# Forget-gate projection folded into the K/V weight group of the projection phase, with the gate accumulator moved into a weight buffer and small retiming in the norm phase

A Trainium2 kernel in raw Bass, reviewed for correctness before it was run.

## The reference

~~~python
import jax, jax.numpy as jnp
from jax import lax
import numpy as np
D_MODEL = 1024
BATCH = 1
SEQ = 2048
DEPTH = 1
CHUNK = 64
HEAD_DIM = 64
FOX_HEADS = 8
SWA_HEADS = 8
SWA_KV_HEADS = 2
WINDOW = 128
WINDOW_CHUNKS = WINDOW // CHUNK
Q_BLOCK = 128
FOX_WIDTH = FOX_HEADS * HEAD_DIM
SWA_WIDTH = SWA_HEADS * HEAD_DIM
SWA_KV_WIDTH = SWA_KV_HEADS * HEAD_DIM
SPLIT_SIZES = (FOX_WIDTH, FOX_WIDTH, FOX_WIDTH, FOX_HEADS, FOX_WIDTH,
               SWA_WIDTH, SWA_KV_WIDTH, SWA_KV_WIDTH, SWA_WIDTH,
               D_MODEL, D_MODEL)
D_IN = sum(SPLIT_SIZES)
EPS = 1e-6
NEG_INF = -1e30
kernel_name = "hybrid_fox_swa_gated_block"
def _rms_norm(x, g):
    xf = x.astype(jnp.float32)
    y = xf * lax.rsqrt(jnp.mean(xf * xf, axis=-1, keepdims=True) + EPS)
    return (y * g.astype(jnp.float32)).astype(x.dtype)
def _fox_attention(q, k, v, log_f):
    B, S, H, Dh = q.shape
    F = jnp.transpose(jnp.cumsum(log_f, axis=1), (0, 2, 1))
    scale = Dh ** -0.5
    outs = []
    for blk in range(S // Q_BLOCK):
        qs = blk * Q_BLOCK
        qe = qs + Q_BLOCK
        logits = jnp.einsum('bqhd,bkhd->bhqk', q[:, qs:qe], k[:, :qe]).astype(jnp.float32) * scale
        logits = logits + F[:, :, qs:qe, None] - F[:, :, None, :qe]
        causal = (qs + jnp.arange(Q_BLOCK))[:, None] >= jnp.arange(qe)[None, :]
        logits = jnp.where(causal, logits, NEG_INF)
        p = jax.nn.softmax(logits, axis=-1).astype(v.dtype)
        outs.append(jnp.einsum('bhqk,bkhd->bqhd', p, v[:, :qe]))
    return jnp.concatenate(outs, axis=1)
def _swa_attention(q, k, v, sinks):
    B, S, H, Dh = q.shape
    KVH = k.shape[2]
    G = H // KVH
    NC = S // CHUNK
    WK = WINDOW_CHUNKS * CHUNK
    qc = q.reshape(B, NC, CHUNK, KVH, G, Dh)
    def band(t):
        tc = t.reshape(B, NC, CHUNK, KVH, Dh)
        tp = jnp.pad(tc, ((0, 0), (WINDOW_CHUNKS - 1, 0), (0, 0), (0, 0), (0, 0)))
        return jnp.concatenate([tp[:, w:w + NC] for w in range(WINDOW_CHUNKS)], axis=2)
    kb, vb = band(k), band(v)
    logits = jnp.einsum('bcqhgd,bcshd->bchgqs', qc, kb).astype(jnp.float32) * (Dh ** -0.5)
    slopes = (2.0 ** (-8.0 * jnp.arange(1, H + 1, dtype=jnp.float32) / H)).reshape(KVH, G)
    qi = jnp.arange(CHUNK)[:, None]
    kj = jnp.arange(WK)[None, :]
    dist = jnp.abs((WINDOW_CHUNKS - 1) * CHUNK + qi - kj).astype(jnp.float32)
    logits = logits - slopes[:, :, None, None] * dist
    key_chunk = jnp.arange(NC)[:, None] - (WINDOW_CHUNKS - 1) + (jnp.arange(WK) // CHUNK)[None, :]
    valid = key_chunk >= 0
    logits = jnp.where(valid[None, :, None, None, None, :], logits, NEG_INF)
    sink = jnp.broadcast_to(sinks.astype(jnp.float32).reshape(KVH, G)[None, None, :, :, None, None],
                            logits.shape[:-1] + (1,))
    p = jax.nn.softmax(jnp.concatenate([logits, sink], axis=-1), axis=-1)[..., :WK]
    out = jnp.einsum('bchgqs,bcshd->bcqhgd', p.astype(v.dtype), vb)
    return out.reshape(B, S, H * Dh)
def setup_inputs(seed: int = 0) -> dict:
    key = jax.random.key(seed)
    ks = jax.random.split(key, 16)
    f32 = jnp.float32
    nrm = lambda k, shape, s: jax.random.normal(k, shape, f32) * s
    return {
        "x": nrm(ks[0], (BATCH, SEQ, D_MODEL), 1.0),
        "c": nrm(ks[1], (BATCH, D_MODEL), 1.0),
        "w_ada": nrm(ks[2], (DEPTH, D_MODEL, 3 * D_MODEL), 0.5 * D_MODEL ** -0.5),
        "b_ada": nrm(ks[3], (DEPTH, 3 * D_MODEL), 0.01),
        "norm_g": 1.0 + nrm(ks[4], (DEPTH, D_MODEL), 0.02),
        "w_in": nrm(ks[5], (DEPTH, D_MODEL, D_IN), D_MODEL ** -0.5),
        "b_forget": jax.random.uniform(ks[6], (DEPTH, FOX_HEADS), f32, 1.0, 4.0),
        "fox_q_g": 1.0 + nrm(ks[7], (DEPTH, HEAD_DIM), 0.02),
        "fox_k_g": 1.0 + nrm(ks[8], (DEPTH, HEAD_DIM), 0.02),
        "w_o_fox": nrm(ks[9], (DEPTH, FOX_WIDTH, D_MODEL), FOX_WIDTH ** -0.5),
        "swa_q_g": 1.0 + nrm(ks[10], (DEPTH, HEAD_DIM), 0.02),
        "swa_k_g": 1.0 + nrm(ks[11], (DEPTH, HEAD_DIM), 0.02),
        "swa_sinks": nrm(ks[12], (DEPTH, SWA_HEADS), 0.5),
        "w_o_swa": nrm(ks[13], (DEPTH, SWA_WIDTH, D_MODEL), SWA_WIDTH ** -0.5),
        "w_out": nrm(ks[14], (DEPTH, D_MODEL, D_MODEL), D_MODEL ** -0.5),
    }
def reference(x, c, w_ada, b_ada, norm_g, w_in, b_forget, fox_q_g, fox_k_g, w_o_fox,
              swa_q_g, swa_k_g, swa_sinks, w_o_swa, w_out):
    B, S, D = x.shape
    offsets = [int(o) for o in np.cumsum(SPLIT_SIZES)[:-1]]
    for layer in range(DEPTH):
        ada = jax.nn.silu(c) @ w_ada[layer] + b_ada[layer]
        shift, scale, gate = jnp.split(ada, 3, axis=-1)
        h = _rms_norm(x, norm_g[layer]) * (1.0 + scale[:, None, :]) + shift[:, None, :]
        proj = h @ w_in[layer]
        (qa, ka, va, fa, za, qb, kb, vb, zb, ga, gb) = jnp.split(proj, offsets, axis=-1)
        qa = _rms_norm(qa.reshape(B, S, FOX_HEADS, HEAD_DIM), fox_q_g[layer])
        ka = _rms_norm(ka.reshape(B, S, FOX_HEADS, HEAD_DIM), fox_k_g[layer])
        va = va.reshape(B, S, FOX_HEADS, HEAD_DIM)
        log_f = jax.nn.log_sigmoid(fa.astype(jnp.float32) + b_forget[layer].astype(jnp.float32))
        ya = _fox_attention(qa, ka, va, log_f).reshape(B, S, FOX_WIDTH)
        ya = (ya * jax.nn.silu(za)) @ w_o_fox[layer]
        qb = _rms_norm(qb.reshape(B, S, SWA_HEADS, HEAD_DIM), swa_q_g[layer])
        kb = _rms_norm(kb.reshape(B, S, SWA_KV_HEADS, HEAD_DIM), swa_k_g[layer])
        vb = vb.reshape(B, S, SWA_KV_HEADS, HEAD_DIM)
        yb = _swa_attention(qb, kb, vb, swa_sinks[layer])
        yb = (yb * jax.nn.silu(zb)) @ w_o_swa[layer]
        merged = jax.nn.sigmoid(ga) * ya + jax.nn.sigmoid(gb) * yb
        x = x + gate[:, None, :] * (merged @ w_out[layer])
    return x
_drawn_inputs = setup_inputs
def setup_inputs(seed=0):
    import zlib
    import numpy as np
    out = dict(_drawn_inputs(seed))
    spreads = {}
    factors = {'b_ada': 8.0,
     'norm_g': 8.0,
     'fox_q_g': 8.0,
     'fox_k_g': 8.0,
     'swa_q_g': 8.0,
     'swa_k_g': 8.0,
     'swa_sinks': 8.0}
    for name, (base, spread) in spreads.items():
        noise = np.random.default_rng([zlib.crc32(name.encode()), seed]).standard_normal(out[name].shape)
        drawn = base * np.exp(spread * noise) if base else spread * noise
        out[name] = __import__('jax').numpy.asarray(drawn.astype(out[name].dtype))
    for name, factor in factors.items():
        out[name] = (out[name] * factor).astype(out[name].dtype)
    return out
~~~

## The kernel before

This version passed the check below.

Parts that the change does not touch are left out, as marked.

~~~python
from contextlib import ExitStack
import numpy as np
import concourse.bass as bass
from concourse import mybir
from concourse.alu_op_type import AluOpType as ALU
F32 = mybir.dt.float32
F32R = mybir.dt.float32r
ACT = mybir.ActivationFunctionType
AX = mybir.AxisListType
P = 128
D = 1024
S = 2048
KT = D // P
TT = S // P
HD = 64
FOX_H, SWA_H, KV_H = 8, 8, 2
FW, SW, KW = FOX_H * HD, SWA_H * HD, KV_H * HD
CHUNK = 64
COLS = 512
RAW = 4
EPS = 1e-6
NEG = -1e30
QK_SCALE = HD ** -0.5
C_Q, C_K, C_V, C_F = 0, FW, 2 * FW, 3 * FW
C_ZA = C_F + FOX_H
C_QB = C_ZA + FW
C_KB = C_QB + SW
C_VB = C_KB + KW
C_ZB = C_VB + KW
C_GA = C_ZB + SW
C_GB = C_GA + D
D_IN = C_GB + D
R_Q, R_K, R_QB, R_KB = 0, FW, 2 * FW, 2 * FW + SW
class Steps:
# ... lines 35 to 47 left out
    def end(self, iterations):
        assert self.local == self.per, (self.local, self.per)
        self.n = self.base + iterations * self.per
def identity(pool, tile, done):
    pool.memset(tile, 0.0).then_inc(done, 1)
    pool.wait_ge(done, 1)
    pool.affine_select(out=tile, in_=tile, compare_op=ALU.not_equal, fill=1.0, base=0,
                       pattern=[[-1, P]], channel_multiplier=1).then_inc(done, 1)
def condition_and_norm(nc, io, keep):
    ctx = ExitStack()
    sb = lambda name, shape, dt=F32: ctx.enter_context(nc.sbuf_tensor(name, shape, dt))
    sem = lambda name: ctx.enter_context(nc.semaphore(name))
    NADA = 2 * KT
    WR, XR = 3, 6
    PAIR = 2 * P
    NPAIR = S // PAIR
    k_dve = lambda b: 0 if b < NPAIR // 2 else 3 if b < NPAIR - 1 else KT // 2
    KA = 6
    with ctx:
        wada = [sb(f"wada{k}", [P, 2 * D]) for k in range(WR)]
        xin = [sb(f"xin{k}", [P, D]) for k in range(XR)]
        squares = sb("squares", [P, D])
        hf = [sb(f"hf{k}", [P, KT, PAIR]) for k in range(2)]
        c_raw, bias, ng = sb("c_raw", [P, KT]), sb("bias", [P, NADA]), sb("ng", [P, KT])
        acc, mulA = sb("acc", [P, NADA]), sb("mulA", [P, KT])
        ss, sd, rstd = sb("ss", [P, TT]), sb("sd", [P, TT]), sb("rstd", [P, TT])
        ps_x = [ctx.enter_context(nc.psum_tensor(f"ps_x{k}", [P, KT, PAIR], F32)) for k in range(2)]
# ... lines 75 to 87 left out
        def _(sp):
            with nc.allow_non_contiguous_dma(reason="columns of small vectors"):
                sp.dma_start(c_raw[:], io["c"].rearrange("a (k p) -> p (a k)", p=P)).then_inc(small_in, 16)
                sp.dma_start(bias[:], io["b_ada"][:, 0:2 * D].rearrange("a (k p) -> p (a k)", p=P)).then_inc(small_in, 16)
                sp.dma_start(ng[:], io["norm_g"].rearrange("a (k p) -> p (a k)", p=P)).then_inc(small_in, 16)
            for k in range(KT):
                if k >= WR:
                    sp.wait_ge(ada_mm, k - WR + 1)
                sp.dma_start(wada[k % WR][:], io["w_ada"][0, k * P:(k + 1) * P, 0:2 * D]).then_inc(wada_in[k % WR], 16)
        @block.gpsimd
        def _(pool):
            def load(t):
                if t >= XR:
                    pool.wait_ge(xt_done, t - XR + 1)
                if t < TT:
                    pool.dma_start(xin[t % XR][:], io["x"][0, t * P:(t + 1) * P, :]).then_inc(x_in[t % XR], 16)
            for t in range(XR):
                if t == 2:
# ... lines 106 to 110 left out
            for b in range(NPAIR):
                pool.wait_ge(hi_done, b + 1)
                tok = slice(b * PAIR, (b + 1) * PAIR)
                ks = slice(k_dve(b), KT)
                nc.gpsimd.tensor_tensor(keep["hTl"][:, ks, tok], hf[b % 2][:, ks, :], keep["hTh"][:, ks, tok].bitcast(F32),
                                        ALU.subtract).then_inc(lo_done, 1)
                for t in (XR + 2 * b + 4, XR + 2 * b + 5):
                    if t < TT:
                        load(t)
                if b == NPAIR - 3:
                    for k in range(RAW):
                        pool.dma_start(keep["wraw"][k][:], io["w_in"][0, k * P:(k + 1) * P, C_Q:C_Q + COLS]
                                       ).then_inc(keep["w_in"][k], 16)
        @block.tensor
        def _(pe):
            def flip(t):
                b = t // 2
                pe.wait_ge(xn_done, t + 1)
                if b >= 2 and t % 2 == 0:
                    pe.wait_ge(full_act, KA * (b - 1))
                    pe.wait_ge(full_dve, (KT - KA) * (b - 1))
                for k in range(KT):
                    mm = nc.tensor.transpose(ps_x[b % 2][:, k, t % 2 * P:(t % 2 + 1) * P],
                                             xin[t % XR][:, k * P:(k + 1) * P], keep["ident"][:])
                mm.then_inc(xt_done, 1)
            pe.wait_ge(siluc_done, 1)
            for k in range(KT):
                pe.wait_ge(wada_in[k % WR], 16 * (k // WR + 1))
                for n in range(0, 2 * D, 512):
                    mm = nc.tensor.matmul(ada_row[:, n:n + 512], keep["siluc"][:, k:k + 1], wada[k % WR][:, n:n + 512],
                                          start=k == 0, stop=k == KT - 1)
                mm.then_inc(ada_mm, 1)
                if k == KT // 2:
                    pe.wait_ge(id_done, 2)
# ... lines 145 to 148 left out
            for m in range(NADA):
                mm = nc.tensor.matmul(ada_cols[:, m:m + 1], row[:, m * P:(m + 1) * P], one[:], start=True, stop=True)
            mm.then_inc(cols_done, 1)
            pe.wait_ge(cols_read, 1)
            for t in range(2, TT):
                flip(t)
        @block.scalar
        def _(act):
            act.wait_ge(small_in, 48)
            nc.scalar.activation(keep["siluc"][:], c_raw[:], ACT.Silu).then_inc(siluc_done, 1)
            def root(t):
                act.wait_ge(var_done, t + 1)
                nc.scalar.activation(sd[:, t:t + 1], ss[:, t:t + 1], ACT.Sqrt).then_inc(sd_done, 1)
            def normalise(t):
                if t + 1 < TT:
                    root(t + 1)
                act.wait_ge(rstd_done, t + 1)
                nc.scalar.activation(xin[t % XR][:], xin[t % XR][:], ACT.Copy, scale=rstd[:, t:t + 1]).then_inc(xn_done, 1)
            root(0)
            for t in range(XR - 2):
                normalise(t)
            act.wait_ge(ada_mm, KT)
            nc.scalar.activation(row[:, 0:D], ada_row[:, 0:D], ACT.Copy).then_inc(row_act, 1)
            normalise(XR - 2)
            act.wait_ge(ab_ready, 1)
            for b in range(NPAIR):
# ... lines 175 to 177 left out
                if b >= 2 + NPAIR // 2:
                    act.wait_ge(lo_dve, b - 1 - NPAIR // 2)
                for k in range(KA):
                    nc.scalar.activation(hf[b % 2][:, k, :], ps_x[b % 2][:, k, :], ACT.Identity,
# ... lines 182 to 186 left out
        def _(dve):
# ... lines 188 to 215 left out
            for b in range(NPAIR):
# ... lines 217 to 220 left out
                if b >= 2 + NPAIR // 2:
                    dve.wait_ge(lo_dve, b - 1 - NPAIR // 2)
                for k in range(KA, KT):
                    nc.vector.tensor_scalar(hf[b % 2][:, k, :], ps_x[b % 2][:, k, :], mulA[:, k:k + 1], acc[:, k:k + 1],
# ... lines 225 to 228 left out
                dve.wait_ge(full_dve, (KT - KA) * (b + 1))
                nc.vector.tensor_copy(keep["hTh"][:, :, tok], hf[b % 2][:]).then_inc(hi_done, 1)
                if k_dve(b):
                    ks = slice(0, k_dve(b))
                    dve.wait_ge(hi_done, b + 1)
                    nc.vector.tensor_tensor(keep["hTl"][:, ks, tok], hf[b % 2][:, ks, :],
                                            keep["hTh"][:, ks, tok].bitcast(F32), ALU.subtract).then_inc(lo_dve, 1)
def project(nc, io, keep, dram):
    ctx = ExitStack()
    sb = lambda name, shape, dt=F32: ctx.enter_context(nc.sbuf_tensor(name, shape, dt))
    sem = lambda name: ctx.enter_context(nc.semaphore(name))
    hTh, hTl = keep["hTh"], keep["hTl"]
    BANKS, ST, WG = 4, 4, 2
    NT = S // COLS
    N_NORM, N_Z, N_G = 3, 2, 2 * D // COLS
    G_NORM = 0
    G_KV = G_NORM + N_NORM
    G_V = G_KV + 1
    G_Z = G_V + 1
    G_F = G_Z + N_Z
    G_G = G_F + 1
    T_F = TT * G_F
    T_G = T_F + NT
    with ctx:
        wraw = keep["wraw"]
        Wh, Wl = sb("Wh", [P, KT, COLS], F32R), sb("Wl", [P, KT, COLS], F32R)
        st = [sb(f"st{k}", [P, COLS]) for k in range(ST)]
        qn = [sb(f"qn{k}", [P, COLS]) for k in range(2)]
        qT = [sb(f"qT{k}", [P, COLS]) for k in range(2)]
        sq = sb("sq", [P, COLS])
        var, sd, rs = sb("var", [P, 2, FOX_H]), sb("nsd", [P, 2, FOX_H]), sb("nrs", [P, 2, FOX_H])
        gains = sb("gains", [P, 4, HD])
        bf, one = sb("bf", [FOX_H, 1]), sb("one", [FOX_H, 1])
        fl = sb("fl", [FOX_H, S])
        fu = [t[0:FOX_H, :] for t in (*qn, *qT)]
        wg = [sb(f"wg{k}", [P, D]) for k in range(WG)]
        gacc = sb("gacc", [1, D])
        bank = [ctx.enter_context(nc.psum_tensor(f"pj{k}", [P, COLS], F32)) for k in range(BANKS)]
        tbank = [ctx.enter_context(nc.psum_tensor(f"pt{k}", [P, 4, P], F32)) for k in range(2)]
        gbank = [ctx.enter_context(nc.psum_tensor(f"pg{k}", [P, 512], F32)) for k in range(2)]
        small_in, credits = sem("j_small"), sem("j_credits")
        w_in = keep["w_in"]
        w_hi, w_split, w_free = sem("j_whi"), sem("j_wsplit"), sem("j_wfree")
        mm_done, dve_free, act_free = sem("j_mm"), sem("j_dfree"), sem("j_afree")
        sq_done, var_done, sd_done, qn_done = sem("j_sq"), sem("j_var"), sem("j_sd"), sem("j_qn")
        qt_done, qT_done = sem("j_qt"), sem("j_qTd")
        qT_stored = [sem(f"j_qs{k}") for k in range(2)]
        st_dve, st_act = sem("j_std"), sem("j_sta")
        stored = [sem(f"j_st{k}") for k in range(ST)]
        sig_done, ln_done, f_done, f_stored = sem("j_sig"), sem("j_ln"), sem("j_f"), sem("j_fs")
        wg_in = [sem(f"j_wg{k}") for k in range(WG)]
        g_mm, g_acc, g_stored = sem("j_gmm"), sem("j_gacc"), sem("j_gs")
        gains_ready = sem("j_gains")
        act_steps, dve_steps = sem("j_act"), sem("j_dve")
        block = ctx.enter_context(nc.Block())
        def norm_loop(eng, body):
            with eng.Fori(0, N_NORM) as i:
                body(i)
        @block.gpsimd
        def _(pool):
            pool.sem_inc(w_split, RAW)
            def load(g, col0, k0=0):
                for k in range(k0, KT):
                    n = g * KT + k
                    pool.wait_ge(w_split, n + 1)
                    pool.dma_start(wraw[k % RAW][:], io["w_in"][0, k * P:(k + 1) * P, bass.ds(col0, COLS)]
                                   ).then_inc(w_in[k % RAW], 16)
            load(0, C_Q, RAW)
            load(1, C_K)
            load(2, C_QB)
            load(G_KV, C_KB)
            load(G_V, C_V)
            with pool.Fori(0, N_Z) as i:
                load(i + G_Z, i * (C_ZB - C_ZA) + C_ZA)
            load(G_F, C_F)
            with pool.Fori(0, N_G) as i:
                load(i + G_G, i * COLS + C_GA)
        @block.sync
        def _(sp):
            for n, name in enumerate(("fox_q_g", "fox_k_g", "swa_q_g", "swa_k_g")):
                sp.dma_start(gains[:, n, :], io[name].to_broadcast([P, HD])).then_inc(small_in, 16)
            with nc.allow_non_contiguous_dma(reason="columns of small vectors"):
                sp.dma_start(bf[:], io["b_forget"].rearrange("a h -> h a")).then_inc(small_in, 16)
            sp.dma_start(gacc[:], io["b_ada"][:, 2 * D:3 * D]).then_inc(small_in, 16)
            def store_norm(g, row0, heads):
                for t in range(TT):
                    sp.wait_ge(qT_done, g * TT + t + 2 + 1)
                    sp.dma_start(dram["qk"][bass.ds(row0, heads * HD), t * P:(t + 1) * P]
                                 .rearrange("(b p) n -> p b n", p=P),
                                 qT[t % 2][:, 0:heads * HD].rearrange("p (b n) -> p b n", n=P)
                                 ).then_inc(qT_stored[t % 2], 16)
            def load_gate(k0):
                for k in (k0, k0 + 1):
                    if k >= WG:
                        sp.wait_ge(g_mm, k - WG + 1)
                    sp.dma_start(wg[k % WG][:], io["w_ada"][0, k * P:(k + 1) * P, 2 * D:3 * D]).then_inc(wg_in[k % WG], 16)
            load_gate(0)
            with sp.Fori(0, N_NORM) as i:
                store_norm(i, i * COLS + R_Q, FOX_H)
            load_gate(2)
            for t in range(TT):
                sp.wait_ge(qT_done, N_NORM * TT + t + 2 + 1)
                sp.dma_start(dram["qk"][R_KB:R_KB + KW, t * P:(t + 1) * P], qT[t % 2][:, 0:P]).then_inc(qT_stored[t % 2], 16)
                sp.wait_ge(st_dve, t + 1)
                sp.dma_start(dram["v"][t * P:(t + 1) * P, FW:FW + KW], st[t % ST][:, 0:KW]).then_inc(stored[t % ST], 16)
            load_gate(4)
            for t in range(TT):
                sp.wait_ge(st_dve, TT + t + 1)
                sp.dma_start(dram["v"][t * P:(t + 1) * P, 0:FW], st[t % ST][:]).then_inc(stored[t % ST], 16)
            load_gate(6)
            with sp.Fori(0, N_Z) as i:
                for t in range(TT):
                    sp.wait_ge(st_dve, i * TT + (2 * TT + t + 1))
                    sp.dma_start(dram["z"][t * P:(t + 1) * P, bass.ds(i * COLS, COLS)], st[t % ST][:]).then_inc(stored[t % ST], 16)
            for b in range(NT):
                sp.wait_ge(f_done, b + 1)
                sp.dma_start(dram["f"][:, b * COLS:(b + 1) * COLS], fl[:, b * COLS:(b + 1) * COLS]).then_inc(f_stored, 16)
            sp.wait_ge(g_acc, D // 512)
            sp.dma_start(dram["gate"], gacc[:]).then_inc(g_stored, 16)
            with sp.Fori(0, N_G) as i:
                for t in range(TT):
                    m, b = t // NT, t % NT
                    sp.wait_ge(st_act, i * TT + (t + 1))
                    sp.dma_start(dram["g"][bass.ds(i * COLS + m * P, P), b * COLS:(b + 1) * COLS], st[t % ST][:]).then_inc(stored[t % ST], 16)
            sp.wait_ge(g_stored, 16)
            sp.wait_ge(f_stored, 16 * NT)
            for k in range(2):
                sp.wait_ge(qT_stored[k], 16 * (N_NORM + 1) * TT // 2 + 16)
            for k in range(ST):
                sp.wait_ge(stored[k], 16 * (2 + N_Z + N_G) * TT // ST)
        @block.tensor
        def _(pe):
            pe.sem_inc(w_free, KT - 1)
            pe.sem_inc(qt_done, 2)
            def three(out, a_hi, a_lo, b_hi, b_lo, first, last):
                nc.tensor.matmul(out, a_hi, b_hi, start=first, stop=False)
                nc.tensor.matmul(out, a_hi, b_lo, start=False, stop=False)
                return nc.tensor.matmul(out, a_lo, b_hi, start=False, stop=last)
            def tile(g, t, tiles, free_sem, free_at, operands, width):
                pe.wait_ge(free_sem, free_at)
                for k in range(KT):
# ... lines 370 to 372 left out
                    if t == tiles - 1 and k < KT - 1:
                        mm.then_inc(w_free, 1)
                mm.then_inc(mm_done, 1)
            def tokens_by_cols(t, width):
                tok = slice(t * P, (t + 1) * P)
                return lambda k: (hTh[:, k, tok], hTl[:, k, tok], Wh[:, k, 0:width], Wl[:, k, 0:width])
            def cols_by_tokens(m, b):
                c, tok = slice(m * P, (m + 1) * P), slice(b * COLS, (b + 1) * COLS)
                return lambda k: (Wh[:, k, c], Wl[:, k, c], hTh[:, k, tok], hTl[:, k, tok])
            def flip(g, t, heads):
                pe.wait_ge(qn_done, g * TT + t + 1)
                pe.wait_ge(qT_done, g * TT + t + 1)
                for b in range(heads * HD // P):
                    mm = nc.tensor.transpose(tbank[t % 2][:, b, :], qn[t % 2][:, b * P:(b + 1) * P], keep["ident"][:])
                mm.then_inc(qt_done, 1)
            def token_tile(g, t, width=COLS):
                tile(g, t, TT, dve_free, g * TT + t + 1, tokens_by_cols(t, width), width)
            def gate_tiles(k0):
                for k in (k0, k0 + 1):
                    pe.wait_ge(wg_in[k % WG], 16 * (k // WG + 1))
                    for n in range(D // 512):
                        mm = nc.tensor.matmul(gbank[n][0:1, :], keep["siluc"][:, k:k + 1], wg[k % WG][:, n * 512:(n + 1) * 512],
                                              start=k == 0, stop=k == KT - 1)
                    mm.then_inc(g_mm, 1)
            token_tile(0, 0)
            token_tile(0, 1)
            with pe.Fori(0, N_NORM) as i:
                for t in range(2, TT + 2):
                    token_tile(i + t // TT, t % TT)
                    flip(i, t - 2, FOX_H)
            gate_tiles(0)
            for t in range(2, TT):
                token_tile(G_KV, t, 2 * KW)
                flip(G_KV, t - 2, KV_H)
            gate_tiles(2)
            for t in range(TT):
                token_tile(G_V, t)
                if t < 2:
                    flip(G_KV, TT - 2 + t, KV_H)
            gate_tiles(4)
            with pe.Fori(0, N_Z) as i:
                for t in range(TT):
                    token_tile(i + G_Z, t)
            gate_tiles(6)
            pe.wait_ge(dve_free, T_F + BANKS)
            for t in range(NT):
                tile(G_F, t, NT, act_free, t + 1, cols_by_tokens(0, t), COLS)
            with pe.Fori(0, N_G) as i:
                for t in range(TT):
                    tile(i + G_G, t, TT, act_free, i * TT + (NT + t + 1), cols_by_tokens(t // NT, t % NT), COLS)
        @block.scalar
        def _(act):
            act.sem_inc(qT_done, 2)
            act.sem_inc(act_free, BANKS)
            act.sem_inc(qT_stored[0], 16)
            act.sem_inc(qT_stored[1], 16)
            def split_high(g, tiles_before, first=False):
                for k in range(KT):
                    act.wait_ge(w_in[k % RAW], g * (16 * KT // RAW) + 16 * (k // RAW + 1))
                    if k < KT - 1:
                        act.wait_ge(w_free, g * (KT - 1) + (k + 1))
                    elif not first:
                        act.wait_ge(mm_done, tiles_before)
                    nc.scalar.activation(Wh[:, k, :], wraw[k % RAW][:], ACT.Copy).then_inc(w_hi, 1)
            def squares(g, t, heads):
                w = heads * HD
                n = g * TT + t
                act.wait_ge(mm_done, n + 1)
                act.wait_ge(var_done, n + 1)
                nc.scalar.activation(sq[:, 0:w], bank[t % BANKS][:, 0:w], ACT.Square).then_inc(sq_done, 1)
                act.wait_ge(var_done, n + 2)
                nc.scalar.activation(sd[:, t % 2, 0:heads], var[:, t % 2, 0:heads], ACT.Sqrt).then_inc(sd_done, 1)
            def copy_out(g, t, heads):
                w = heads * HD
                act.wait_ge(qt_done, g * TT + t + 2 + 1)
                act.wait_ge(qT_stored[t % 2], g * (8 * TT) + 16 * (t // 2 + 1))
                nc.scalar.activation(qT[t % 2][:, 0:w], tbank[t % 2][:, 0:w // P, :].rearrange("p b n -> p (b n)"),
                                     ACT.Copy).then_inc(qT_done, 1)
            split_high(0, 0, first=True)
            squares(0, 0, FOX_H)
            squares(0, 1, FOX_H)
            with act.Fori(0, N_NORM) as i:
                for t in range(2, TT + 2):
                    if t == TT - 1:
                        split_high(i + 1, i * TT + TT)
                    squares(i + t // TT, t % TT, FOX_H)
                    copy_out(i, t - 2, FOX_H)
            for t in range(2, TT):
                if t == TT - 1:
                    split_high(G_V, G_V * TT)
                squares(G_KV, t, KV_H)
                copy_out(G_KV, t - 2, KV_H)
            copy_out(G_KV, TT - 2, KV_H)
            copy_out(G_KV, TT - 1, KV_H)
            split_high(G_Z, G_Z * TT)
            with act.Fori(0, N_Z) as i:
                for t in range(TT):
                    if t == TT - 1:
                        split_high(i + (G_Z + 1), i * TT + (G_Z + 1) * TT)
                    act.wait_ge(mm_done, i * TT + (G_Z * TT + t + 1))
                    act.wait_ge(stored[t % ST], i * (16 * TT // ST) + 16 * (2 * TT // ST + t // ST))
                    nc.scalar.activation(st[t % ST][:], bank[t % BANKS][:], ACT.Sigmoid).then_inc(sig_done, 1)
            steps = Steps(act, act_steps)
            act.wait_ge(small_in, 96)
            act.wait_ge(qt_done, G_V * TT + 2)
            for k in range(2):
                act.wait_ge(qT_stored[k], 16 * (G_V * TT // 2) + 16)
            for b in range(NT):
                cols = slice(b * COLS, (b + 1) * COLS)
                if b == NT - 1:
                    split_high(G_G, T_G)
                act.wait_ge(mm_done, T_F + b + 1)
                steps.did(nc.scalar.activation(fu[b], bank[b % BANKS][0:FOX_H, :], ACT.Identity, bias=bf[:, 0:1]))
                steps.settle(nc.scalar.activation(fl[:, cols], bank[b % BANKS][0:FOX_H, :], ACT.Abs, bias=bf[:, 0:1]))
                act.sem_inc(act_free, 1)
            steps.settle(nc.scalar.activation(fl[:], fl[:], ACT.Exp, scale=-1.0))
            nc.scalar.activation(fl[:], fl[:], ACT.Ln, bias=1.0).then_inc(ln_done, 1)
            def gate_group(i, another):
                for t in range(TT):
                    if another and t == TT - 1:
                        split_high(i + (G_G + 1), i * TT + (T_G + TT))
                    act.wait_ge(mm_done, i * TT + (T_G + t + 1))
                    act.wait_ge(stored[t % ST], i * (16 * TT // ST) + 16 * ((2 + N_Z) * TT // ST + t // ST))
                    nc.scalar.activation(st[t % ST][:], bank[t % BANKS][:], ACT.Sigmoid).then_inc(st_act, 1)
                    act.wait_ge(st_act, i * TT + (t + 1))
                    act.sem_inc(act_free, 1)
# ... lines 499 to 502 left out
        def _(dve):
            dve.sem_inc(dve_free, BANKS)
            dve.sem_inc(var_done, 1)
            steps = Steps(dve, dve_steps)
            def split_low(g):
                for k in range(KT):
                    n = g * KT + k
                    dve.wait_ge(w_hi, n + 1)
                    nc.vector.tensor_tensor(Wl[:, k, :], wraw[k % RAW][:], Wh[:, k, :].bitcast(F32),
                                            ALU.subtract).then_inc(w_split, 1)
            def normalise(g, t, heads, gain, copy_v):
                w, u = heads * HD, t % 2
                n = g * TT + t
                by_head = lambda ap: ap[:, 0:w].rearrange("p (h d) -> p h d", d=HD)
                dve.wait_ge(sq_done, n + 1)
                steps.settle(nc.vector.tensor_reduce(var[:, u, 0:heads], by_head(sq), AX.X, ALU.add))
                nc.vector.tensor_scalar(var[:, u, 0:heads], var[:, u, 0:heads], 1.0 / HD, EPS, ALU.mult, ALU.add
                                        ).then_inc(var_done, 1)
                if copy_v:
                    if t >= ST:
                        dve.wait_ge(stored[t % ST], 16 * (t // ST))
                    nc.vector.tensor_copy(st[t % ST][:, 0:KW], bank[t % BANKS][:, KW:2 * KW]).then_inc(st_dve, 1)
                dve.wait_ge(sd_done, n + 1)
                steps.settle(nc.vector.reciprocal(rs[:, u, 0:heads], sd[:, u, 0:heads]))
                dve.wait_ge(qt_done, n + 1)
                nc.vector.tensor_tensor(by_head(qn[u]), by_head(bank[t % BANKS]),
                                        rs[:, u, 0:heads].unsqueeze(2).to_broadcast([P, heads, HD]), ALU.mult
                                        ).then_inc(dve_free, 1)
                dve.wait_ge(dve_free, n + 1 + BANKS)
                nc.vector.tensor_tensor(by_head(qn[u]), by_head(qn[u]),
                                        gains[:, bass.ds(gain, 1), :].to_broadcast([P, heads, HD]), ALU.mult
                                        ).then_inc(qn_done, 1)
            split_low(0)
            dve.wait_ge(small_in, 96)
            for n in (0, 2):
                nc.vector.tensor_scalar(gains[:, n, :], gains[:, n, :], QK_SCALE, None, ALU.mult).then_inc(gains_ready, 1)
            dve.wait_ge(gains_ready, 2)
            normalise(0, 0, FOX_H, 0, False)
            normalise(0, 1, FOX_H, 0, False)
            with dve.Fori(0, N_NORM) as i:
                steps.loop(i, 2 * TT + 2)
                for t in range(2, TT + 2):
                    if t == TT - 1:
                        split_low(i + 1)
                    if t >= TT:
                        dve.wait_ge(sq_done, i * TT + (t + 1))
                        steps.settle(nc.vector.tensor_copy(st[t % TT][:, 0:KW], bank[t % BANKS][:, KW:2 * KW]))
# ... lines 550 to 556 left out
            for t in range(TT):
                if t == TT - 1:
                    split_low(G_Z)
                dve.wait_ge(mm_done, G_V * TT + t + 1)
                dve.wait_ge(stored[t % ST], 16 * (TT // ST + t // ST))
                nc.vector.tensor_copy(st[t % ST][:], bank[t % BANKS][:]).then_inc(dve_free, 1)
                dve.wait_ge(dve_free, G_V * TT + t + 1 + BANKS)
                dve.sem_inc(st_dve, 1)
            with dve.Fori(0, N_Z) as i:
                for t in range(TT):
                    if t == TT - 1:
                        split_low(i + (G_Z + 1))
                    dve.wait_ge(sig_done, i * TT + (t + 1))
                    nc.vector.tensor_tensor(st[t % ST][:], st[t % ST][:], bank[t % BANKS][:], ALU.mult).then_inc(dve_free, 1)
                    dve.wait_ge(dve_free, i * TT + (G_Z * TT + t + 1 + BANKS))
                    dve.sem_inc(st_dve, 1)
            steps.settle(nc.vector.memset(one[:], 1.0))
            split_low(G_G)
            dve.wait_ge(g_mm, KT)
            for n in range(D // 512):
                nc.vector.tensor_tensor(gacc[:, n * 512:(n + 1) * 512], gbank[n][0:1, :], gacc[:, n * 512:(n + 1) * 512],
                                        ALU.add).then_inc(g_acc, 1)
            dve.wait_ge(ln_done, 1)
            for b in range(NT):
                part = fl[:, b * COLS:(b + 1) * COLS]
                steps.settle(nc.vector.tensor_scalar(fu[b], fu[b], 0.0, None, ALU.min))
                steps.settle(nc.vector.tensor_tensor(fu[b], part, fu[b], ALU.subtract))
                nc.vector.tensor_tensor_scan(part, one[:].to_broadcast([FOX_H, COLS]), fu[b],
                                             fl[:, b * COLS - 1:b * COLS] if b else 0.0,
# ... lines 586 to 589 left out
def attend(nc, io, keep, dram):
    ctx = ExitStack()
    sb = lambda name, shape, dt=F32: ctx.enter_context(nc.sbuf_tensor(name, shape, dt))
    sem = lambda name: ctx.enter_context(nc.semaphore(name))
    yT = keep["yT"]
    QUAD = 4
    HALF = 1024
    with ctx:
        raw = {"q": sb("raw_q", [P, S]), "k": sb("raw_k", [P, S])}
        Q = [sb(f"Q{k}", [P, S], F32R) for k in range(2)]
        Kh, Kl = sb("Kh", [P, 2, S], F32R), sb("Kl", [P, 2, S], F32R)
        V = [sb(f"V{k}", [P, TT, 2 * HD]) for k in range(2)]
        ZY = [sb(f"ZY{k}", [P, TT, 2 * HD]) for k in range(2)]
        PT = [sb(f"PT{k}", [P, 4 * P]) for k in range(3)]
# ... lines 604 to 606 left out
        WIN = 2 * P
        SPAN = WIN + 1
        logits = [ctx.enter_context(nc.psum_tensor(f"lg{k}", [P, HALF], F32)) for k in range(2)]
        flips = [ctx.enter_context(nc.psum_tensor(f"fl{k}", [P, 4 * P], F32)) for k in range(2)]
        outs = [ctx.enter_context(nc.psum_tensor(f"ot{k}", [P, 512], F32)) for k in range(2)]
        def part(tag, swa):
            s = lambda name: sem(f"{tag}_{name}")
            own = lambda name, shape, dt=F32: ctx2.enter_context(nc.sbuf_tensor(name, shape, dt))
# ... lines 615 to 632 left out
            ITER = (SWA_H if swa else FOX_H) // QUAD
            LAG = 1
# ... lines 635 to 639 left out
            NR = len(rows)
            PER_HEADS = NR // (2 if swa else QUAD)
# ... lines 642 to 700 left out
            LEAD = 2 if swa else 1
            AHEAD_ROW = 5
# ... lines 703 to 722 left out
            def _(sp):
                if swa:
                    sp.dma_start(sinks[:], io["swa_sinks"].to_broadcast([P, SWA_H])).then_inc(bias_in[0], 16)
                def load_raw(x, n, total):
                    if n:
# ... lines 728 to 739 left out
                if swa:
                    for x in "qk":
                        sp.sem_inc(raw_in[x], 64)
                    sp.dma_start(V[0][:], dram["v"][:, FW:FW + KW].rearrange("(t p) n -> p t n", p=P)).then_inc(v_in, 16)
                    load_z(0, 0)
                    load_z(0, 1)
# ... lines 746 to 751 left out
                else:
# ... lines 753 to 768 left out
                    for x in "qk":
                        sp.wait_ge(raw_in[x], 32 * (FOX_H + 2))
            @block.gpsimd
            def _(pool):
# ... lines 773 to 780 left out
                def low_q(n, hh):
                    pool.wait_ge(hi_done["q"], n + 1)
                    low = q_slot(hh)[HD:P, :]
                    pool.tensor_tensor(low, raw["q"][HD:P, :], low.bitcast(F32), ALU.subtract).then_inc(split_done["q"], 1)
                    pool.wait_ge(split_done["q"], n + 1)
                def low_k(n, u):
# ... lines 787 to 800 left out
            def _(act):
                act.sem_inc(copy_act, n_act)
                act.sem_inc(yt_done, NYT)
                def high_q(n, hh):
                    act.wait_ge(raw_in["q"], n * 32 + 32)
                    nc.scalar.activation(q_slot(hh), raw["q"][:], ACT.Copy).then_inc(hi_done["q"], 1)
                def high_k(n, u):
                    act.wait_ge(raw_in["k"], n * 32 + 32)
                    nc.scalar.activation(Kh[:, u, :], raw["k"][:], ACT.Copy).then_inc(hi_done["k"], 1)
                def high(i, hh):
                    part = NCH // (NR // PER_HEADS)
# ... lines 812 to 835 left out
                def keep_yt(i, r):
# ... lines 837 to 841 left out
                    nc.scalar.activation(yT[:, bass.ds(tile, 1), qb * P:qb * P + w].rearrange("p a n -> p (a n)"),
                                         flips[order % 2][:, 0:w], ACT.Copy).then_inc(copy_act, 1)
                    until(act, copy_act, i, n_act, n + 1)
                    act.sem_inc(yt_done, 1)
# ... lines 846 to 1035 left out
def split_rows(nc, ctx, tag, sources, ring, Wh, Wl):
    RING = len(ring)
    w_in = [ctx.enter_context(nc.semaphore(f"{tag}_win{k}")) for k in range(RING)]
    w_hi, w_split = (ctx.enter_context(nc.semaphore(f"{tag}_{n}")) for n in ("whi", "wsplit"))
# ... lines 1040 to 1051 left out
def merge(nc, io, keep, dram):
    ctx = ExitStack()
    sb = lambda name, shape, dt=F32: ctx.enter_context(nc.sbuf_tensor(name, shape, dt))
    sem = lambda name: ctx.enter_context(nc.semaphore(name))
    yT = keep["yT"]
    TB = 256
    NB, BK = S // TB, FW // P
    with ctx:
# ... lines 1060 to 1063 left out
        pa = [ctx.enter_context(nc.psum_tensor(f"pa{k}", [P, 512], F32)) for k in range(4)]
        pb = [ctx.enter_context(nc.psum_tensor(f"pb{k}", [P, 512], F32)) for k in range(4)]
# ... lines 1066 to 1073 left out
        PER = 2 * KT
# ... lines 1075 to 1152 left out
def output(nc, io, keep, dram, out):
    ctx = ExitStack()
    sb = lambda name, shape, dt=F32: ctx.enter_context(nc.sbuf_tensor(name, shape, dt))
    sem = lambda name: ctx.enter_context(nc.semaphore(name))
    yT = keep["yT"]
    N = 512
    with ctx:
# ... lines 1160 to 1164 left out
        po = [ctx.enter_context(nc.psum_tensor(f"po{k}", [P, D], F32)) for k in range(2)]
# ... lines 1166 to 1243 left out
def build(nc, io, out):
    scratch = lambda name, shape: nc.dram_tensor(name, shape, F32).ap()
# ... lines 1246 to 1253 left out
    with ExitStack() as ctx:
        keep = {"ident": ctx.enter_context(nc.sbuf_tensor("ident", [P, P], F32)),
                "siluc": ctx.enter_context(nc.sbuf_tensor("siluc", [P, KT], F32))}
        with ExitStack() as early:
            keep["hTh"] = early.enter_context(nc.sbuf_tensor("hTh", [P, KT, S], F32R))
            keep["hTl"] = early.enter_context(nc.sbuf_tensor("hTl", [P, KT, S], F32R))
            keep["wraw"] = [early.enter_context(nc.sbuf_tensor(f"wraw{k}", [P, COLS], F32)) for k in range(RAW)]
            keep["w_in"] = [ctx.enter_context(nc.semaphore(f"w_in{k}")) for k in range(RAW)]
            condition_and_norm(nc, io, keep)
            project(nc, io, keep, dram)
        keep["yT"] = ctx.enter_context(nc.sbuf_tensor("yT", [P, KT, S], F32))
# ... lines 1265 to 1267 left out
_INS = ["x", "c", "w_ada", "b_ada", "norm_g", "w_in", "b_forget", "fox_q_g", "fox_k_g", "w_o_fox",
        "swa_q_g", "swa_k_g", "swa_sinks", "w_o_swa", "w_out"]
def kernel(**inputs):
# ... lines 1271 to 1276 left out
    for name in _INS:
        a = _np.ascontiguousarray(inputs[name])
        arrays[f"in_{name}"] = a
        io[name] = nc.dram_tensor(f"in_{name}", a.shape, _mybir.dt.from_np(a.dtype), kind="ExternalInput").ap()
    out = nc.dram_tensor("out", (1, S, D), F32, kind="ExternalOutput").ap()
# ... lines 1282 to 1284 left out
~~~

## The change

The forget-gate projection needs only eight columns, yet it used to occupy a whole 512-column weight group with its own load, split and matmul pass. The change loads those eight columns once and splits them into high and low parts. It places them beside the K/V columns so that K/V token tiles 2 to 15 produce the forget logits too. Tiles 0 and 1 are computed directly, the rest are transposed into place, and the group is dropped from the schedule. The gate accumulator reuses a finished `wg` buffer, and the norm phase moves one more slice to the Vector engine and prefetches weights one pair earlier.

~~~diff
--- before.py
+++ after.py
@@ -60,9 +60,9 @@
     NADA = 2 * KT
     WR, XR = 3, 6
     PAIR = 2 * P
     NPAIR = S // PAIR
-    k_dve = lambda b: 0 if b < NPAIR // 2 else 3 if b < NPAIR - 1 else KT // 2
+    k_dve = lambda b: 0 if b < NPAIR // 2 else 3 if b < NPAIR - 1 else 5
     KA = 6
     with ctx:
         wada = [sb(f"wada{k}", [P, 2 * D]) for k in range(WR)]
         xin = [sb(f"xin{k}", [P, D]) for k in range(XR)]
@@ -116,9 +116,9 @@
                                         ALU.subtract).then_inc(lo_done, 1)
                 for t in (XR + 2 * b + 4, XR + 2 * b + 5):
                     if t < TT:
                         load(t)
-                if b == NPAIR - 3:
+                if b == NPAIR - 4:
                     for k in range(RAW):
                         pool.dma_start(keep["wraw"][k][:], io["w_in"][0, k * P:(k + 1) * P, C_Q:C_Q + COLS]
                                        ).then_inc(keep["w_in"][k], 16)
         @block.tensor
@@ -244,11 +244,10 @@
     G_NORM = 0
     G_KV = G_NORM + N_NORM
     G_V = G_KV + 1
     G_Z = G_V + 1
-    G_F = G_Z + N_Z
-    G_G = G_F + 1
-    T_F = TT * G_F
+    G_G = G_Z + N_Z
+    T_F = TT * G_G
     T_G = T_F + NT
     with ctx:
         wraw = keep["wraw"]
         Wh, Wl = sb("Wh", [P, KT, COLS], F32R), sb("Wl", [P, KT, COLS], F32R)
@@ -258,12 +257,14 @@
         sq = sb("sq", [P, COLS])
         var, sd, rs = sb("var", [P, 2, FOX_H]), sb("nsd", [P, 2, FOX_H]), sb("nrs", [P, 2, FOX_H])
         gains = sb("gains", [P, 4, HD])
         bf, one = sb("bf", [FOX_H, 1]), sb("one", [FOX_H, 1])
+        wf, wfh, wfl = sb("wf", [P, KT, FOX_H]), sb("wfh", [P, KT, FOX_H], F32R), sb("wfl", [P, KT, FOX_H], F32R)
+        f_tok = sb("f_tok", [P, TT, FOX_H])
         fl = sb("fl", [FOX_H, S])
         fu = [t[0:FOX_H, :] for t in (*qn, *qT)]
         wg = [sb(f"wg{k}", [P, D]) for k in range(WG)]
-        gacc = sb("gacc", [1, D])
+        gacc = wg[0][0:1, :]
         bank = [ctx.enter_context(nc.psum_tensor(f"pj{k}", [P, COLS], F32)) for k in range(BANKS)]
         tbank = [ctx.enter_context(nc.psum_tensor(f"pt{k}", [P, 4, P], F32)) for k in range(2)]
         gbank = [ctx.enter_context(nc.psum_tensor(f"pg{k}", [P, 512], F32)) for k in range(2)]
         small_in, credits = sem("j_small"), sem("j_credits")
@@ -276,10 +277,11 @@
         st_dve, st_act = sem("j_std"), sem("j_sta")
         stored = [sem(f"j_st{k}") for k in range(ST)]
         sig_done, ln_done, f_done, f_stored = sem("j_sig"), sem("j_ln"), sem("j_f"), sem("j_fs")
         wg_in = [sem(f"j_wg{k}") for k in range(WG)]
-        g_mm, g_acc, g_stored = sem("j_gmm"), sem("j_gacc"), sem("j_gs")
+        g_mm, g_acc, g_stored, gb_in = sem("j_gmm"), sem("j_gacc"), sem("j_gs"), sem("j_gb")
         gains_ready = sem("j_gains")
+        wf_hi, wf_split, wf_placed, f_tok_done = sem("j_wfh"), sem("j_wfs"), sem("j_wfp"), sem("j_ftok")
         act_steps, dve_steps = sem("j_act"), sem("j_dve")
         block = ctx.enter_context(nc.Block())
         def norm_loop(eng, body):
             with eng.Fori(0, N_NORM) as i:
@@ -299,18 +301,17 @@
             load(G_KV, C_KB)
             load(G_V, C_V)
             with pool.Fori(0, N_Z) as i:
                 load(i + G_Z, i * (C_ZB - C_ZA) + C_ZA)
-            load(G_F, C_F)
             with pool.Fori(0, N_G) as i:
                 load(i + G_G, i * COLS + C_GA)
         @block.sync
         def _(sp):
             for n, name in enumerate(("fox_q_g", "fox_k_g", "swa_q_g", "swa_k_g")):
                 sp.dma_start(gains[:, n, :], io[name].to_broadcast([P, HD])).then_inc(small_in, 16)
             with nc.allow_non_contiguous_dma(reason="columns of small vectors"):
                 sp.dma_start(bf[:], io["b_forget"].rearrange("a h -> h a")).then_inc(small_in, 16)
-            sp.dma_start(gacc[:], io["b_ada"][:, 2 * D:3 * D]).then_inc(small_in, 16)
+                sp.dma_start(wf[:], io["w_in"][0, :, C_F:C_F + FOX_H].rearrange("(k p) n -> p k n", p=P)).then_inc(small_in, 16)
             def store_norm(g, row0, heads):
                 for t in range(TT):
                     sp.wait_ge(qT_done, g * TT + t + 2 + 1)
                     sp.dma_start(dram["qk"][bass.ds(row0, heads * HD), t * P:(t + 1) * P]
@@ -339,13 +340,15 @@
             with sp.Fori(0, N_Z) as i:
                 for t in range(TT):
                     sp.wait_ge(st_dve, i * TT + (2 * TT + t + 1))
                     sp.dma_start(dram["z"][t * P:(t + 1) * P, bass.ds(i * COLS, COLS)], st[t % ST][:]).then_inc(stored[t % ST], 16)
+            sp.wait_ge(g_mm, KT)
+            sp.dma_start(gacc, io["b_ada"][:, 2 * D:3 * D]).then_inc(gb_in, 16)
             for b in range(NT):
                 sp.wait_ge(f_done, b + 1)
                 sp.dma_start(dram["f"][:, b * COLS:(b + 1) * COLS], fl[:, b * COLS:(b + 1) * COLS]).then_inc(f_stored, 16)
             sp.wait_ge(g_acc, D // 512)
-            sp.dma_start(dram["gate"], gacc[:]).then_inc(g_stored, 16)
+            sp.dma_start(dram["gate"], gacc).then_inc(g_stored, 16)
             with sp.Fori(0, N_G) as i:
                 for t in range(TT):
                     m, b = t // NT, t % NT
                     sp.wait_ge(st_act, i * TT + (t + 1))
@@ -400,10 +403,11 @@
                 for t in range(2, TT + 2):
                     token_tile(i + t // TT, t % TT)
                     flip(i, t - 2, FOX_H)
             gate_tiles(0)
+            pe.wait_ge(wf_placed, 2)
             for t in range(2, TT):
-                token_tile(G_KV, t, 2 * KW)
+                token_tile(G_KV, t, 2 * KW + FOX_H)
                 flip(G_KV, t - 2, KV_H)
             gate_tiles(2)
             for t in range(TT):
                 token_tile(G_V, t)
@@ -414,10 +418,20 @@
                 for t in range(TT):
                     token_tile(i + G_Z, t)
             gate_tiles(6)
             pe.wait_ge(dve_free, T_F + BANKS)
+            pe.wait_ge(f_tok_done, TT - 2)
             for t in range(NT):
-                tile(G_F, t, NT, act_free, t + 1, cols_by_tokens(0, t), COLS)
+                pe.wait_ge(act_free, t + 1)
+                if t == 0:
+                    tok = slice(0, 2 * P)
+                    for k in range(KT):
+                        three(bank[0][0:FOX_H, tok], wfh[:, k, :], wfl[:, k, :], hTh[:, k, tok], hTl[:, k, tok],
+                              k == 0, k == KT - 1)
+                for j in range(2 if t == 0 else 0, NT):
+                    mm = nc.tensor.transpose(bank[t % BANKS][0:FOX_H, j * P:(j + 1) * P], f_tok[:, t * NT + j, :],
+                                             keep["ident"][:])
+                mm.then_inc(mm_done, 1)
             with pe.Fori(0, N_G) as i:
                 for t in range(TT):
                     tile(i + G_G, t, TT, act_free, i * TT + (NT + t + 1), cols_by_tokens(t // NT, t % NT), COLS)
         @block.scalar
@@ -450,14 +464,20 @@
                                      ACT.Copy).then_inc(qT_done, 1)
             split_high(0, 0, first=True)
             squares(0, 0, FOX_H)
             squares(0, 1, FOX_H)
+            act.wait_ge(small_in, 96)
+            nc.scalar.activation(wfh[:], wf[:], ACT.Copy).then_inc(wf_hi, 1)
             with act.Fori(0, N_NORM) as i:
                 for t in range(2, TT + 2):
                     if t == TT - 1:
                         split_high(i + 1, i * TT + TT)
                     squares(i + t // TT, t % TT, FOX_H)
                     copy_out(i, t - 2, FOX_H)
+            act.wait_ge(mm_done, G_KV * TT + 2)
+            act.wait_ge(wf_split, 1)
+            nc.scalar.activation(Wh[:, :, 2 * KW:2 * KW + FOX_H], wfh[:].bitcast(F32), ACT.Copy).then_inc(wf_placed, 1)
+            nc.scalar.activation(Wl[:, :, 2 * KW:2 * KW + FOX_H], wfl[:].bitcast(F32), ACT.Copy).then_inc(wf_placed, 1)
             for t in range(2, TT):
                 if t == TT - 1:
                     split_high(G_V, G_V * TT)
                 squares(G_KV, t, KV_H)
@@ -478,10 +498,8 @@
             for k in range(2):
                 act.wait_ge(qT_stored[k], 16 * (G_V * TT // 2) + 16)
             for b in range(NT):
                 cols = slice(b * COLS, (b + 1) * COLS)
-                if b == NT - 1:
-                    split_high(G_G, T_G)
                 act.wait_ge(mm_done, T_F + b + 1)
                 steps.did(nc.scalar.activation(fu[b], bank[b % BANKS][0:FOX_H, :], ACT.Identity, bias=bf[:, 0:1]))
                 steps.settle(nc.scalar.activation(fl[:, cols], bank[b % BANKS][0:FOX_H, :], ACT.Abs, bias=bf[:, 0:1]))
                 act.sem_inc(act_free, 1)
@@ -521,8 +539,9 @@
                 if copy_v:
                     if t >= ST:
                         dve.wait_ge(stored[t % ST], 16 * (t // ST))
                     nc.vector.tensor_copy(st[t % ST][:, 0:KW], bank[t % BANKS][:, KW:2 * KW]).then_inc(st_dve, 1)
+                    nc.vector.tensor_copy(f_tok[:, t, :], bank[t % BANKS][:, 2 * KW:2 * KW + FOX_H]).then_inc(f_tok_done, 1)
                 dve.wait_ge(sd_done, n + 1)
                 steps.settle(nc.vector.reciprocal(rs[:, u, 0:heads], sd[:, u, 0:heads]))
                 dve.wait_ge(qt_done, n + 1)
                 nc.vector.tensor_tensor(by_head(qn[u]), by_head(bank[t % BANKS]),
@@ -536,8 +555,10 @@
             dve.wait_ge(small_in, 96)
             for n in (0, 2):
                 nc.vector.tensor_scalar(gains[:, n, :], gains[:, n, :], QK_SCALE, None, ALU.mult).then_inc(gains_ready, 1)
             dve.wait_ge(gains_ready, 2)
+            dve.wait_ge(wf_hi, 1)
+            nc.vector.tensor_tensor(wfl[:], wf[:], wfh[:].bitcast(F32), ALU.subtract).then_inc(wf_split, 1)
             normalise(0, 0, FOX_H, 0, False)
             normalise(0, 1, FOX_H, 0, False)
             with dve.Fori(0, N_NORM) as i:
                 steps.loop(i, 2 * TT + 2)
@@ -570,10 +591,10 @@
                     nc.vector.tensor_tensor(st[t % ST][:], st[t % ST][:], bank[t % BANKS][:], ALU.mult).then_inc(dve_free, 1)
                     dve.wait_ge(dve_free, i * TT + (G_Z * TT + t + 1 + BANKS))
                     dve.sem_inc(st_dve, 1)
             steps.settle(nc.vector.memset(one[:], 1.0))
-            split_low(G_G)
             dve.wait_ge(g_mm, KT)
+            dve.wait_ge(gb_in, 16)
             for n in range(D // 512):
                 nc.vector.tensor_tensor(gacc[:, n * 512:(n + 1) * 512], gbank[n][0:1, :], gacc[:, n * 512:(n + 1) * 512],
                                         ALU.add).then_inc(g_acc, 1)
             dve.wait_ge(ln_done, 1)
~~~

## The check

The check is the build for the chip, then a run in the instruction-level simulator with its race detector on. The run must end, and the outputs must be finite and agree with the reference within bounds. The ways it can end:

A. it passes
B. a data race: two accesses to the same memory (SBUF, PSUM or DRAM) that nothing orders, a PSUM bank conflict among them
C. a semaphore race: a wait that different increments can meet, or an increment or clear that is not ordered with a wait and can change what the wait sees
D. deadlock or hang: instructions wait on each other for ever, whether the build finds the cycle, the simulator stops, or the run times out
E. NaN or inf turns up in an output or on the way
F. wrong values: finite, but they differ from the reference by more than the check allows
G. a read of memory that was never written or still holds another tile's data, or an access out of bounds
H. the build refuses the kernel: no space, an operand or instruction that the hardware rules do not allow, or a check of the builder such as low-precision accumulation
I. the chip stops the program with an error

## The review, before the run

**Start-up handshake between ScalarE and VectorE (least trusted place).** The new high/low split of `wf` crosses engines, so both orders need tracing.

ScalarE runs `split_high(0, 0, first=True)`, `squares(0, 0, FOX_H)`, `squares(0, 1, FOX_H)`. Only then does it run `nc.scalar.activation(wfh[:], wf[:], ACT.Copy).then_inc(wf_hi, 1)`.

Inside `squares(0, 0)`, n = 0. It waits `var_done` >= 1, issues the Square, then waits `act.wait_ge(var_done, n + 2)`, which is 2.

The only increments of `var_done` in the code shown are `dve.sem_inc(var_done, 1)` at the start and one per `normalise`, on its `tensor_scalar`. Reaching 2 therefore needs `normalise(0, 0)`.

VectorE runs `split_low(0)`, the gains scaling and `dve.wait_ge(gains_ready, 2)`. It then meets the new `dve.wait_ge(wf_hi, 1)`, which stands before `normalise(0, 0, FOX_H, 0, False)`.

- VectorE holds at `wf_hi` = 0 and needs ScalarE to get past both `squares`.
- ScalarE holds at `var_done` = 1 and needs VectorE to run `normalise(0, 0)`.

Both queues execute waits in order, and nothing else increments either semaphore. The cycle closes on the first tile. TensorE then starves: after four tiles it needs `dve_free` >= 5, and its first flip needs `qn_done`. SP and Pool stop behind them. Putting the `wfh` copy ahead of `squares(0, 0)`, or the `wfl` subtract after the two `normalise` calls, would break the cycle.

**Group renumbering: safe.** `G_G` = 7, `T_F` = 112 and `T_G` = 116.
- The Z loops now issue `split_high(7, 112)` and `split_low(7)` at i = 1, replacing the removed calls.
- `w_free` for group 7 needs 49 + k + 1, which is 7 initial, 42 from groups 0 to 5, and k + 1 from group 6.
- `load(i + G_G, ...)` follows group 6 without a gap in `w_in` or `w_split`.

**Column placement in `Wh`/`Wl`: safe.** ScalarE waits `mm_done` >= 50, so K/V tiles 0 and 1 are finished, and `wf_split`. TensorE waits `wf_placed` >= 2. The overwrite by group 4 is ordered through `w_free` (for the last slice, k = 7, through `mm_done`), then `w_hi`. Recopying values already rounded to F32R should not change them.

**`f_tok`: safe.** Tiles 2 to 15 give 14 increments, matching `TT - 2`, assuming the unshown Vector loop over K/V uses the same range as ScalarE's. The copy from the bank precedes the `dve_free` increment in the same queue, exactly as the existing V copy does.

**F banks: safe.**
- TensorE waits `dve_free` >= 116, which is 4 + 112, before reusing them.
- In bank 0 the accumulation over columns 0:256 ends before the transposes write 256:512. The Trainium skill's "PSUM — Partial Sum Buffer" page says a later `first_mm` clears bits and not data, so the finished sums survive.
- `f_tok[:, t * NT + j, :]` maps correctly because `COLS // P` = `NT` = 4. Each t adds one `mm_done`, reaching 116.

**`gacc` in `wg[0]`: safe.** SP waits `g_mm` >= 8 before the bias DMA, VectorE waits `gb_in` >= 16, and the store waits `g_acc` >= 2.

**`small_in`: safe.** Four gains, `bf` and `wf` make 96.

**Norm phase: safe.** With `k_dve(7)` = 5, VectorE takes slices 0:5 and Pool takes 5:8, which are disjoint. `wraw` is separately allocated, so prefetching at b = 4 overlaps nothing.

**Space and operands: no objection found.** About 1.25 KiB per partition is added and 4 KiB removed. Widths of 264, 256 and 8 are even.

**Numerics.** The three-product scheme is kept for every forget column, so no loss of precision is expected if the program ran.

Chances: A 2, B 1, C 1, D 92, E 0.5, F 1, G 0.5, H 1.5, I 0.5.

Forecast: D.

## The result

The version deadlocked.

~~~text
DeadlockException: Deadlock detected!
simulate(): machine quiescent with 10 timeline(s) still parked — deadlock:
  core 0 I-1552: parked on SemWait { wait: SyncWait { sync_type: semaphore, id: 144, ant_name: Some("j_qn"), wait_mode: sem_ge_reg, wait_value: None, wait_reg: Some("PE_tmp_1549") }, receive_overhead_ns: 12 }
  core 0 I-16703: parked on SemWait { wait: SyncWait { sync_type: semaphore, id: 146, ant_name: Some("j_qTd"), wait_mode: sem_ge_reg, wait_value: None, wait_reg: Some("SP_tmp_911") }, receive_overhead_ns: 0 }
  core 0 I-3932: parked on SemWait { wait: SyncWait { sync_type: semaphore, id: 142, ant_name: Some("j_var"), wait_mode: sem_ge_imm, wait_value: Some(2), wait_reg: None }, receive_overhead_ns: 8 }
  core 0 I-3934: parked on DeviceAcquire { device: Engine { engine: Activation, component: WAIT_STAGE }, role: OTHER, parts: DeviceParts { mask: 65535, mode: 0 } }
  core 0 I-4843: parked on SemWait { wait: SyncWait { sync_type: semaphore, id: 166, ant_name: Some("j_wfh"), wait_mode: sem_ge_imm, wait_value: Some(1), wait_reg: None }, receive_overhead_ns: 7 }
  core 0 I-4845: parked on DeviceAcquire { device: Engine { engine: DVE, component: WAIT_STAGE }, role: OTHER, parts: DeviceParts { mask: 65535, mode: 0 } }
  core 0 I-4847: parked on DeviceAcquire { device: Engine { engine: DVE, component: WAIT_STAGE }, role: OTHER, parts: DeviceParts { mask: 65535, mode: 0 } }
  core 0 I-4849: parked on DeviceAcquire { device: Engine { engine: DVE, component: WAIT_STAGE }, role: OTHER, parts: DeviceParts { mask: 65535, mode: 0 } }
  core 0 I-4851: parked on DeviceAcquire { device: Engine { engine: DVE, component: WAIT_STAGE }, role: OTHER, parts: DeviceParts { mask: 65535, mode: 0 } }
  core 0 I-685: parked on SemWait { wait: SyncWait { sync_type: semaphore, id: 136, ant_name: Some("j_wsplit"), wait_mode: sem_ge_imm, wait_value: Some(13), wait_reg: None }, receive_overhead_ns: 8 }
  Core 0: DVE waits for ACT, ACT waits for DVE.
  The program has branches, so an instruction said to be still to come may never run.
  Core 0: DVE is stuck at I-4843 (TensorTensor, kernel.py:560): j_wfh (Sem166) is 0 and must be >= 1. ACT I-3939 (Activation, kernel.py:469) would add 1, but comes 4 instructions after I-3932, where ACT is stuck.
  Core 0: ACT is stuck at I-3932 (Activation, kernel.py:458): j_var (Sem142) is 1 and must be >= 2. DVE I-4847 (TensorScalarPtr, kernel.py:537) would add 1, but comes 2 instructions after I-4843, where DVE is stuck; 31 more instructions would add to it.
[cut]
~~~

## The repair

A later version passed the same check. Against the failing version:

~~~diff
--- before.py
+++ after.py
@@ -457,22 +457,22 @@
                 act.wait_ge(var_done, n + 2)
                 nc.scalar.activation(sd[:, t % 2, 0:heads], var[:, t % 2, 0:heads], ACT.Sqrt).then_inc(sd_done, 1)
             def copy_out(g, t, heads):
                 w = heads * HD
                 act.wait_ge(qt_done, g * TT + t + 2 + 1)
                 act.wait_ge(qT_stored[t % 2], g * (8 * TT) + 16 * (t // 2 + 1))
                 nc.scalar.activation(qT[t % 2][:, 0:w], tbank[t % 2][:, 0:w // P, :].rearrange("p b n -> p (b n)"),
                                      ACT.Copy).then_inc(qT_done, 1)
             split_high(0, 0, first=True)
+            act.wait_ge(small_in, 96)
+            nc.scalar.activation(wfh[:], wf[:], ACT.Copy).then_inc(wf_hi, 1)
             squares(0, 0, FOX_H)
             squares(0, 1, FOX_H)
-            act.wait_ge(small_in, 96)
-            nc.scalar.activation(wfh[:], wf[:], ACT.Copy).then_inc(wf_hi, 1)
             with act.Fori(0, N_NORM) as i:
                 for t in range(2, TT + 2):
                     if t == TT - 1:
                         split_high(i + 1, i * TT + TT)
                     squares(i + t // TT, t % TT, FOX_H)
                     copy_out(i, t - 2, FOX_H)
             act.wait_ge(mm_done, G_KV * TT + 2)
             act.wait_ge(wf_split, 1)
             nc.scalar.activation(Wh[:, :, 2 * KW:2 * KW + FOX_H], wfh[:].bitcast(F32), ACT.Copy).then_inc(wf_placed, 1)
~~~

## Why

**The fault.** The change adds one dependency from ScalarE to VectorE, `wf_hi`, and puts its two ends on the wrong sides of an existing handshake.

ScalarE's code order in the failing version is:
1. `split_high(0, 0, first=True)`
2. `squares(0, 0, FOX_H)`, which issues a Square, then a Sqrt behind `act.wait_ge(var_done, n + 2)`
3. `squares(0, 1, FOX_H)`
4. `act.wait_ge(small_in, 96)`
5. `nc.scalar.activation(wfh[:], wf[:], ACT.Copy).then_inc(wf_hi, 1)`

VectorE's code order is:
1. `split_low(0)`, then the gains scaling
2. `dve.wait_ge(wf_hi, 1)` and the `wfl` subtract
3. `normalise(0, 0, FOX_H, 0, False)`, whose `tensor_scalar` increments `var_done`

**The arithmetic.** `var_done` starts at 1 from `dve.sem_inc(var_done, 1)`. For the first tile n = 0, so the Square's wait for 1 passes and the Sqrt needs 2. The second increment belongs to VectorE's step 3, which lies behind its step 2. Step 2 needs `wf_hi` = 1, which comes from ScalarE's step 5, behind its step 2. Each engine's release sits later in the other's queue.

**The tool's message.** It shows both ends:
- ACT I-3932 (kernel.py:458) finds `j_var` at 1 and needs 2. DVE I-4847 would add 1, two instructions after the one where DVE is stuck.
- DVE I-4843 (kernel.py:560) finds `j_wfh` at 0 and needs 1. ACT I-3939 would add 1, four instructions after I-3932.

The other parked waits follow from these two.
- `j_qn`: PE waits in `flip` for a `qn_done` that `normalise` gives.
- `j_qTd`: SP waits in `store_norm` for a `copy_out` that ScalarE has not reached.
- `j_wsplit` >= 13: Pool has 4 initial counts plus 8 from `split_low(0)`, which is 12. It therefore stops in `load(1, C_K)` at k = 4, where n = 12.

**The repair.** It moves `act.wait_ge(small_in, 96)` and the `wfh` copy to directly after `split_high(0, 0, first=True)`, ahead of `squares(0, 0, FOX_H)`. Moving the copy ahead of the two `squares` calls is what breaks the cycle: ScalarE now gives `wf_hi` before it needs anything from `normalise`.

The `small_in` wait moves with the copy because the copy reads `wf`. It is met without help from either engine, since the six DMAs behind it stand at the head of SP's program with no wait before them. `split_high(0, ...)` needs only `w_in` and the initial `w_free` counts. The later Pool loads need `split_low(0)`, which VectorE runs before its `wf_hi` wait. No new cycle opens.

This is a cure. The wait and the subtract remain, the data order from `wf` to `wfh` to `wfl` is kept, and the repaired version passed the whole check.

Nothing else differs between the two versions. The group renumbering, `f_tok`, the `gacc` view on `wg[0]`, `k_dve` and the earlier prefetch have no part in the fault. The failing run never reached most of that code, but the repaired run executed it and passed.

**Another way out, not run.** Moving VectorE's `wf_hi` wait and the `wfl` subtract behind the two `normalise` calls should also break the cycle, because those calls need nothing from `wfh` or `wfl`.

**Not settled.** The evidence does not show whether either placement costs time.

## On a chip

It would hang on a chip too: both engines would wait on semaphores whose increments lie behind those waits in program order, and the run would end in a timeout. This rests on the code and on two pages of the Trainium skill: "TensorE: Matmul & The Clock Gate" says the ScalarE and VectorE queues are strict FIFO, and "Debugging Trainium Hangs" names unsatisfiable semaphore waits as a cause of hangs. No chip run is shown.

## The review in hindsight

The review named the fault, both waits and the letter. The deciding step was to list each engine's order around the new handshake and put numbers in: `var_done` starts at 1, the Sqrt with n = 0 needs 2, and only `normalise(0, 0)` supplies the second count. The tool printed the same values, 1 against 2 and 0 against 1. The review also proposed putting the `wfh` copy ahead of `squares(0, 0)`, which is the repair that passed.

One detail of the aftermath is out of order: "after four tiles it needs `dve_free` >= 5, and its first flip needs `qn_done`". In code order TensorE runs `token_tile(0, 0)`, `token_tile(0, 1)`, one more tile at t = 2, and then `flip(i, t - 2, FOX_H)`. It stops at `qn_done` after three tiles and never reaches the wait for `dve_free` >= 5. The tool shows PE on `j_qn`. The forecast does not depend on this.

## What to carry to other kernels

When a change adds a semaphore between two engines that already wait on each other, write out both instruction orders around the old handshake and place the new increment and the new wait in them. An increment placed after a wait on the other engine, paired with a new wait placed before the instruction that meets that wait, closes a cycle even though every count adds up. One cure is to issue the producing instruction ahead of that wait; check then that its inputs are ready and its output buffer is free there, and that neither depends on the consumer's later work.
